# A change to a kernel

A Trainium2 kernel in raw Bass. Each change is traced through the code before it is run; then its result is given, and at the end why.

## The inputs

From the reference program:

~~~python
D_MODEL = 1024
BATCH = 1
SEQ = 256
DEPTH = 1
D_MIX = D_MODEL
CONV_CH = D_MIX // 2
CONV_WIDTH = 31
FOX_HEADS = 8
FOX_HEAD_DIM = 64
FOX_WIDTH = FOX_HEADS * FOX_HEAD_DIM
Q_BLOCK = 128
N_MEM = 256
MEM_HEADS = 4
MEM_HEAD_DIM = 128
MEM_INNER = MEM_HEADS * MEM_HEAD_DIM
D_FF = 4 * D_MODEL
EPS = 1e-6
NEG_INF = -1e30
IN_COLS = 2 * CONV_CH + 3 * FOX_WIDTH + FOX_HEADS
N_META = 16
D_MIX_2 = 2 * D_MODEL
SSD_HEAD_DIM = 64
SSD_HEADS = 24
D_SSD = SSD_HEADS * SSD_HEAD_DIM
SSD_GROUPS = 4
SSD_STATE = 128
SSD_CONV = 4
SSD_CHUNK = 128
D_XBC = D_SSD + 2 * SSD_GROUPS * SSD_STATE
D_SC = D_MIX_2 - D_SSD
SC_CONV = 3
D_IN = D_SSD + D_XBC + SSD_HEADS + 3 * D_SC
PEER_HEADS = 8
PEER_KEYS = 128
PEER_EXPERTS = PEER_KEYS * PEER_KEYS
PEER_TOPK = 16
PEER_QDIM = 256
PEER_HALF = PEER_QDIM // 2
PEER_BLOCK = 512
_drawn_inputs = setup_inputs
def setup_inputs(seed=0):
    out = dict(first_inputs(seed))
    for name, value in second_inputs(seed + 1).items():
        if name != "x":
            out[name + "_2"] = value
    return out
def setup_inputs(seed=0):
    import zlib
    import numpy as np
    out = dict(_drawn_inputs(seed))
    spreads = {}
    factors = {'conv_ln_b': 3.039, 'conv_ssd_b_2': 4.47, 'd_skip_2': 4.028, 'g_ffn_2': 3.04}
    for name, (base, spread) in spreads.items():
        noise = np.random.default_rng([zlib.crc32(name.encode()), seed]).standard_normal(out[name].shape)
        drawn = base * np.exp(spread * noise) if base else spread * noise
        out[name] = __import__('jax').numpy.asarray(drawn.astype(out[name].dtype))
    for name, factor in factors.items():
        out[name] = (out[name] * factor).astype(out[name].dtype)
    return out
~~~

## The kernel

This version passes the check below. Parts that the changes do not touch are left out, as marked.

~~~python
from contextlib import ExitStack
import numpy as np
import concourse.bass as bass
from concourse import mybir
P = 128
F32 = mybir.dt.float32
F32R = mybir.dt.float32r
U32 = mybir.dt.uint32
BF16 = mybir.dt.bfloat16
ACT = mybir.ActivationFunctionType
ALU = mybir.AluOpType
AX_X = mybir.AxisListType.X
D = 1024
KT = D // P
T = 256
TT = T // P
EPS = 1e-6
NEG = -1e30
SLOTS = 4
BLK = 1024
# ... lines 21 to 24 left out
FF_CHUNKS = 4 * D // P
META = 16
# ... lines 27 to 34 left out
PEER_H, TOPK, KEYS = 8, 16, 128
HK = PEER_H * TOPK
HALF = KEYS // 2
# ... lines 38 to 40 left out
STREAM = {}
N_BLOCKS = 0
for _name, _n in (("ag", 8), ("qk", 8), ("v", 4), ("mk", 4), ("mv", 4), ("wout", 8), ("mq", 4), ("mo", 4),
                  ("mlp", 2 * FF_CHUNKS), ("xbc", XBC_T), ("sc", 3 * SC_T), ("z", 12), ("wout2", 16),
                  ("wq", 16), ("peer", 2 * KEYS)):
    STREAM[_name] = N_BLOCKS
    N_BLOCKS += _n
GAINS = 6
COL = {}
N_COLS = 0
# ... lines 51 to 55 left out
N_ROWS = 0
# ... lines 57 to 66 left out
class Steps:
    def __init__(self, eng, sem):
        self.eng, self.sem, self.n = eng, sem, 0
    def __call__(self, ins):
        ins.then_inc(self.sem, 1)
        self.n += 1
        return self.n
    def wait(self, n=None):
        self.eng.wait_ge(self.sem, self.n if n is None else n)
def build(nc, stream, gain_cols, cols, rows, post_gains, x, mem, meta, keys_in, out, h2_spill):
    ctx = ExitStack()
    with ctx:
# ... lines 79 to 82 left out
        def sem(name):
            return ctx.enter_context(nc.semaphore(name))
        raw = sb("raw", [P, SLOTS, BLK])
        wh = sb("wh", [P, SLOTS, BLK], F32R)
        wl = sb("wl", [P, SLOTS, BLK], F32R)
        x_at = (nc.sbuf_base + 31) // 32 * 32
        X = sb("X", [P, TT, D])
# ... lines 90 to 99 left out
        gain = sb("gain", [P, GAINS * KT])
# ... lines 101 to 110 left out
        colp = at("colp", [P, N_COLS], 0)
        rowp = at("rowp", [P, N_ROWS], 2304)
        rowg = at("rowg", [P, 3, D], 8768)
        mask = at("mask", [P, 2 * P], 21056)
        memx = at("memx", [P, TT, D], 22080)
# ... lines 116 to 139 left out
        metax = at("metax", [META, D], 124192)
        SCX = at("SCX", [P, 3 * SC_T, TM], 8768)
        SP = at("SP", [P, SC_T, 2 + TM], 21824)
# ... lines 143 to 162 left out
        hid = at("hid", [P, HALF, T], 0)
        gates = at("gates", [P, 2, WIN, T], 65536)
        keys = at("keys", [P, 16, KEYS], 122880)
        SCO = at("SCO", [P, TT, 16, KEYS], 73728)
# ... lines 167 to 179 left out
        hotA2 = at("hotA2", [P, KEYS, BATCH], 120832, BF16)
        hotB2 = at("hotB2", [P, 3, WIN, BATCH], 122880, BF16)
        peer_ah = at("peer_ah", [P, 2, T], 0, F32R, base=x_at)
        peer_al = at("peer_al", [P, 2, T], 2048, F32R, base=x_at)
        hotA = at("hotA", [P, KEYS, BATCH], 4096, BF16, base=x_at)
        numbers = at("numbers", [P, KEYS, BATCH], 6144, BF16, base=x_at)
        hotB = at("hotB", [P, 3, WIN, BATCH], 0, BF16, base=masks_at)
        fin_x = at("fin_x", [P, TT, D], 0)
        fin_g = at("fin_g", [P, D], 8192)
        fin_t = at("fin_t", [P, TT, D], 12288)
        fin_j = at("fin_j", [P, TT, D], 20480)
        Y = ps("Y", [P, TT, D])
        AO = ps("AO", [P, 2, 512])
        M = ps("M", [P, 2, 512])
        THIN = KT * (FOX_H + SSD_H)
        thin_h = at("thin_h", [P, THIN], 0, F32R, base=choice_at)
        thin_l = at("thin_l", [P, THIN], 4 * THIN, F32R, base=choice_at)
        landed = [sem(f"landed{s}") for s in range(SLOTS)]
# ... lines 198 to 204 stand in the diff
        vec_step, act_step, pool_step = sem("vec_step"), sem("act_step"), sem("pool_step")
        norm_ss, norm_rstd, norm_scaled = sem("norm_ss"), sem("norm_rstd"), sem("norm_scaled")
        norm_turned, norm_hi, norm_lo = sem("norm_turned"), sem("norm_hi"), sem("norm_lo")
        v_out, f_prod, mv_out = sem("v_out"), sem("f_prod"), sem("mv_out")
        gate_sig, conv_pad = sem("gate_sig"), sem("conv_pad")
        conv_step, conv_done = sem("conv_step"), sem("conv_done")
        f_z, f_ln, logf, dec_done = sem("f_z"), sem("f_ln"), sem("logf"), sem("dec_done")
        ln_sum, ln_xc, ln_sq, ln_y, ln_silu, ln_hi, ln_lo = (sem(n) for n in (
            "ln_sum", "ln_xc", "ln_sq", "ln_y", "ln_silu", "ln_hi", "ln_lo"))
        at_logit, at_max, at_neg, at_exp, at_inv, at_p = (sem(n) for n in (
            "at_logit", "at_max", "at_neg", "at_exp", "at_inv", "at_p"))
        at_turn, at_pt, at_pv, at_hi, at_lo = (sem(n) for n in ("at_turn", "at_pt", "at_pv", "at_hi", "at_lo"))
        post_ss, post_rstd, post_y, x_ready = sem("post_ss"), sem("post_rstd"), sem("post_y"), sem("x_ready")
        hid_prod, hid_hi, hid_lo = sem("hid_prod"), sem("hid_hi"), sem("hid_lo")
        xconv, xsilu, z_out = sem("xconv"), sem("xsilu"), sem("z_out")
        dt_prod, dt_z, dt_ln, dt_a = sem("dt_prod"), sem("dt_z"), sem("dt_ln"), sem("dt_a")
        sc_y, sc_hi, sc_lo = sem("sc_y"), sem("sc_hi"), sem("sc_lo")
        tr_in, tr_out = sem("tr_in"), sem("tr_out")
        cb_prod, cb_mask, ac_prod, ac_exp = sem("cb_prod"), sem("cb_mask"), sem("ac_prod"), sem("ac_exp")
        xdd_w, xdd_done, xdt_done, xd_done = sem("xdd_w"), sem("xdd_done"), sem("xdt_done"), sem("xd_done")
        st_prod, st_done = sem("st_prod"), sem("st_done")
        au_done, seg_prod, seg_exp, seg_m, y_prod = (sem(n) for n in (
            "au_done", "seg_prod", "seg_exp", "seg_m", "y_prod"))
        off_prod, off_done, y_add, y_gate = sem("off_prod"), sem("off_done"), sem("y_add"), sem("y_gate")
        grp_ss, grp_rstd, grp_y, y_turn, y_hi, y_lo = (sem(n) for n in (
            "grp_ss", "grp_rstd", "grp_y", "y_turn", "y_hi", "y_lo"))
        spilled, s_prod, s_out = sem("spilled"), sem("s_prod"), sem("s_out")
        top_sub, top_exp, top_nat, top_turn, top_T = (sem(n) for n in (
            "top_sub", "top_exp", "top_nat", "top_turn", "top_T"))
        numbered, hot_b, g_prod, g_out = sem("numbered"), sem("hot_b"), sem("g_prod"), sem("g_out")
        ln_var, ln_rstd, fin_rstd = sem("ln_var"), sem("ln_rstd"), sem("fin_rstd")
        fin_in, fin_ss, fin_y, stored = sem("fin_in"), sem("fin_ss"), sem("fin_y"), sem("stored")
        LAST = {k: STREAM[k] + n for k, n in (("qk", 8), ("ag", 8), ("v", 4), ("mk", 4), ("mv", 4), ("wout", 8),
                                              ("mq", 4), ("mo", 4), ("mlp", 2 * FF_CHUNKS), ("xbc", XBC_T),
                                              ("sc", 12), ("z", 12), ("wout2", 16), ("wq", 16),
                                              ("peer", 2 * KEYS))}
        A_BASE = {}
        n_a = 0
        for name, n in (("ag", 8), ("qk", 8), ("mk", 4), ("mq", 4), ("mlp", FF_CHUNKS), ("xbc", XBC_T),
                        ("sc", 12), ("wq", 16), ("peer", KEYS)):
# ... lines 245 to 248 left out
        P0 = STREAM["peer"]
        def down_block(b0, c, n):
            return b0 + 2 * c + 2 if c < n - 1 else b0 + 2 * n - 1
        def pieces(n):
            two = [(X[:, j, :], P, j * P) for j in range(TT)]
            if n == 1:
                return [(memx[:, j, :], P, j * P) for j in range(TT)], mh, ml
            if n == 0 or n in (2, 3, 5):
                return two, xh, xl
            return [(s, r, META + c) for s, r, c in two] + [(metax[:, :], META, 0)], xh, xl
        NORM_TILES = [2, 2, 2, 2, 3, 2]
        units = [("fox", h, j) for h in range(FOX_H) for j in range(TT)]
        fox_units = len(units)
        units += [("mem", h, j) for h in range(MEM_H) for j in range(TT)]
        def unit_keys(u):
            kind, _, j = units[u]
            return P * (j + 1) if kind == "fox" else T
        def unit_dest(u):
            kind, h, j = units[u]
            if kind == "fox":
                r = FOX_D * (h % 2)
                return slice(r, r + FOX_D), mixh[:, CT + h // 2, P * j:P * j + P], mixl[:, CT + h // 2, P * j:P * j + P]
            return slice(0, P), moh[:, h, P * j:P * j + P], mol[:, h, P * j:P * j + P]
# ... lines 272 to 280 stand in the diff
                    sp.dma_start(raw[:, s, :], stream[i * SLOTS + s]).then_inc(landed[s], 16)
# ... lines 282 to 294 stand in the diff
                act.wait_ge(landed[s], (i + b // SLOTS + 1) * 16)
                if not (type(i) is int and 4 * i + b < 4):
                    act.wait_ge(w_used, i * 4 + (b - 3))
                nc.scalar.copy(wh[:, s, :], raw[:, s, :]).then_inc(split_hi, 1)
            def split_ahead(b0, n):
                for j in range(n):
                    split(b0 + 4, j)
            def norm_scale(n, ready=None):
                tiles, _, _ = pieces(n)
                t0 = sum(NORM_TILES[:n])
                for k, (src, r, c) in enumerate(tiles):
                    if ready:
                        ready(k)
                    nc.scalar.activation(xn[0:r, k, :], src, ACT.Square,
                                         accum_out=stat[0:r, k:k + 1]).then_inc(norm_ss, 1)
                for k, (src, r, c) in enumerate(tiles):
                    act.wait_ge(norm_rstd, t0 + k + 1)
                    nc.scalar.activation(xn[0:r, k, :], src, ACT.Copy, scale=stat[0:r, 8 + k:9 + k])\
                        .then_inc(norm_scaled, 1)
            def norm_part(n, k, q):
                tiles, dh, _ = pieces(n)
                _, r, c = tiles[k]
                g = 2 * (sum(NORM_TILES[:n]) + k) + q
                act.wait_ge(norm_turned, g + 1)
                for i in range(4):
                    kt = 4 * q + i
                    ins = nc.scalar.activation(dh[:, kt, c:c + r], M[:, g % 2, P * i:P * i + r], ACT.Copy,
                                               scale=gain[:, n * KT + kt:n * KT + kt + 1])
                ins.then_inc(norm_hi, 1)
            def norm(n, ready=None):
                norm_scale(n, ready)
                for k in range(NORM_TILES[n]):
                    for q in range(2):
                        norm_part(n, k, q)
            def evac(name, j, dest, n=T, scale=1.0, i=0, func=ACT.Copy):
# ... lines 330 to 343 stand in the diff
                split(STREAM["ag"] + 4, j)
            step.eng.wait_ge(a_free, 8)
            nc.scalar.activation(AG[:, CT:, :], AG[:, CT:, :], ACT.Sigmoid).then_inc(gate_sig, 1)
            norm_scale(1, lambda k: act.wait_ge(mem_in, 16) if k == 0 else None)
            for j in range(8):
                evac("qk", j, QK[:, j, :], scale=FOX_D ** -0.5 if j < 4 else 1.0)
                split(STREAM["qk"] + 4, j)
                if 2 <= j < 6:
                    norm_part(1, (j - 2) // 2, j % 2)
            split_ahead(STREAM["v"], 4)
            act.wait_ge(w_used, LAST["v"])
# ... lines 355 to 363 left out
            act.wait_ge(w_used, LAST["mv"])
            nc.scalar.copy(MV[:, :, :], Y[:, 1, :].rearrange("p (j c) -> p j c", j=TT)).then_inc(mv_out, 1)
            def layer_norm(s):
# ... lines 367 to 373 left out
                if s == LN_AT[2]:
                    act.wait_ge(ln_y, 1)
                    for c in range(CT):
                        ins = nc.scalar.activation(SQ[:, c, :], CV[:, c, :], ACT.Silu,
                                                   bias=colp[:, COL["ln_b"] + c:COL["ln_b"] + c + 1],
                                                   scale=colp[:, COL["ln_g"] + c:COL["ln_g"] + c + 1])
# ... lines 380 to 415 left out
            act.wait_ge(w_used, LAST["wout"])
            post(0)
            norm(2, lambda k: act.wait_ge(x_ready, k + 1))
# ... lines 419 to 423 left out
            act.wait_ge(w_used, LAST["mo"])
            post(1)
            norm(3, lambda k: act.wait_ge(x_ready, 2 + k + 1))
            def mlp(name, n, hid, act_, ah, func, base):
                b0 = STREAM[name]
                def hidden(s, i):
                    b = b0 if type(i) is int and i + s == 0 else b0 + 2 * s - 1
                    act.wait_ge(w_used, i * 4 + (b + 1))
# ... lines 432 to 441 left out
                with act.Fori(1, n // 2 - 1) as i:
# ... lines 443 to 448 left out
                for s in range(2):
                    c = 2 * i + s
                    hidden(s, i)
                    if up_block(b0, c) + 4 < N_BLOCKS:
                        split(up_block(b0, c) + 4, 0)
                    high(s, i)
                    if b0 + 2 * c + 4 < N_BLOCKS:
                        split(b0 + 2 * c + 4, 0)
                if b0 + 2 * n - 1 + 4 < N_BLOCKS:
                    split(b0 + 2 * n - 1 + 4, 0)
            mlp("mlp", FF_CHUNKS, mlp_hid, mlp_act, mlp_ah, ACT.Copy, 0)
            post(2)
            def ready4(k):
                if k == TT:
                    act.wait_ge(meta_in, 16)
                else:
                    act.wait_ge(x_ready, 4 + k + 1)
            norm(4, ready4)
# ... lines 467 to 469 left out
            step(nc.scalar.activation(rowp[:, ROW["a_log"]:ROW["a_log"] + SSD_H],
                                      rowp[:, ROW["a_log"]:ROW["a_log"] + SSD_H], ACT.Exp))
# ... lines 472 to 477 left out
            with act.Fori(1, XBC_T // 4) as i:
# ... lines 479 to 486 left out
            with act.Fori(0, SC_T * 3 // 4) as i:
# ... lines 488 to 499 left out
            for j in range(12):
# ... lines 501 to 508 left out
                act.wait_ge(w_used, STREAM["z"] + 4 * g + 4)
# ... lines 510 to 538 left out
            norm(5, lambda k: act.wait_ge(x_ready, 6 + k + 1))
            with act.Fori(0, 4) as i:
# ... lines 541 to 547 left out
            def hidden(c, b, s, i=0):
                act.wait_ge(w_used, i * 4 + (b + 1))
                nc.scalar.activation(hid[:, c, :], AO[:, s % 2, 0:T], ACT.Gelu).then_inc(a_free, 1)
            at_chunk = 0
            for j, until in enumerate(EXP_AT + (HALF,)):
                with act.Fori(at_chunk // 4, until // 4) as i:
                    for s in range(4):
                        hidden(i * 4 + s, P0 + s, s, i)
                        split(P0 + 4, s, i)
# ... lines 557 to 569 left out
            with act.Fori(0, WIN // 2) as i:
                for s in range(2):
                    gates_out(0, 0, i * 2 + s, s)
            def high_part(n, s, slot):
                act.wait_ge(hid_prod, n + (FF_CHUNKS + 1))
                nc.scalar.copy(peer_ah[:, s, :], hid[:, slot, :]).then_inc(hid_hi, 1)
            def both(c, s, i, first):
                high_part(c, s, c)
                if not first:
                    split(P0 + HALF + 3 + 2 * s, 0, i)
                act.wait_ge(hid_lo, c + (FF_CHUNKS + 1))
                split(P0 + HALF + 4 + 2 * s, 0, i)
                nc.scalar.activation(hid[:, c, :], AO[:, s, 0:T], ACT.Gelu).then_inc(a_free, 1)
            for w in range(2):
# ... lines 584 to 588 left out
                with act.Fori(WIN // 2 * w + (w == 0), WIN // 2 * (w + 1)) as i:
# ... lines 590 to 592 left out
            def second(s, i, w):
                c = i * 4 + s
                if not (type(i) is int and c < 2):
                    act.wait_ge(w_used, c + (P0 + 3 * HALF - 1))
                high_part(c + HALF, s % 2, c)
                if not (type(i) is int and (c == 0 or c > HALF - 3)):
                    split(P0 + 3 * HALF + 2 + s, 0, i)
                if w == 2:
                    gates_out(3, 3 * WIN, c, s % 2)
            for i in (0, (1, WIN // 4), (WIN // 4, HALF // 4 - 1), HALF // 4 - 1):
                if type(i) is int:
                    for s in range(4):
                        second(s, i, 3 if i else 2)
                else:
# ... lines 607 to 616 stand in the diff
                                     accum_out=stat[:, 4 + j:5 + j]).then_inc(fin_ss, 1)
            for j in range(TT):
                act.wait_ge(fin_y, 2 + j + 1)
                act.dma_start(out[:, j, :], fin_x[:, j, :]).then_inc(stored, 16)
            act.wait_ge(stored, 32)
        @block.vector
        def _(dve):
            step = Steps(dve, vec_step)
            def split(b0, j, i=0):
                b = b0 + j
                dve.wait_ge(split_hi, i * 4 + (b + 1))
                s = b % SLOTS
                nc.vector.tensor_tensor(wl[:, s, :], raw[:, s, :], wh[:, s, :].bitcast(F32), ALU.subtract)\
                    .then_inc(split_lo, 1)
# ... lines 631 to 633 left out
            def norm_part(n, k, q):
                tiles, dh, dl = pieces(n)
                _, r, c = tiles[k]
                g = 2 * (sum(NORM_TILES[:n]) + k) + q
                dve.wait_ge(norm_hi, g + 1)
                for i in range(4):
                    kt = 4 * q + i
                    ins = nc.vector.scalar_tensor_tensor(
                        out=dl[:, kt, c:c + r], in0=M[:, g % 2, P * i:P * i + r],
                        scalar=gain[:, n * KT + kt:n * KT + kt + 1],
                        in1=dh[:, kt, c:c + r].bitcast(F32), op0=ALU.mult, op1=ALU.subtract)
                ins.then_inc(norm_lo, 1)
            def norm(n):
                for k in range(NORM_TILES[n]):
                    for q in range(2):
                        norm_part(n, k, q)
# ... lines 650 to 659 stand in the diff
            split_ahead(STREAM["ag"], 8)
            dve.wait_ge(gate_sig, 1)
            nc.vector.tensor_tensor(UP[:, :, CONV_W - 1:], AG[:, 0:CT, :], AG[:, CT:, :], ALU.mult)\
                .then_inc(conv_pad, 1)
            dve.wait_ge(conv_pad, 2)
            taps = [(w, c) for w in range(CONV_W) for c in range(CT)]
            def conv(k):
                w, c = taps[k]
                src = UP[:, c, w:w + T]
                if w == 0:
                    nc.vector.tensor_scalar(CV[:, c, :], src, col("conv_w", c * CONV_W), col("conv_b", c),
# ... lines 671 to 676 left out
            done = [0]
            def some_taps(n):
                for k in range(done[0], min(done[0] + n, len(taps))):
                    conv(k)
                done[0] = min(done[0] + n, len(taps))
            for j in range(8):
                split(STREAM["qk"] + 4, j)
                some_taps(3 if 2 <= j < 6 else 5)
                if 2 <= j < 6:
                    norm_part(1, (j - 2) // 2, j % 2)
            for j in range(4):
# ... lines 688 to 694 stand in the diff
            step(nc.vector.tensor_tensor(zf, M[:, 0, 0:16].rearrange("p (j h) -> p j h", j=TT),
                                         bf[:, None, :].to_broadcast([P, TT, FOX_H]), ALU.add))
            step.wait()
            nc.vector.scalar_tensor_tensor(out=z8, in0=zf, scalar=-1.0, in1=zf, op0=ALU.mult, op1=ALU.min)\
                .then_inc(f_z, 1)
            nc.vector.tensor_scalar(zf, zf, 0.0, None, ALU.min).then_inc(f_z, 1)
            some_taps(6)
            dve.wait_ge(f_ln, 1)
            nc.vector.tensor_tensor(zf, zf, z8, ALU.subtract).then_inc(logf, 1)
            for j in range(4):
# ... lines 705 to 736 left out
            def attention(first, last, between=None):
                for s in range(first, last + 4):
# ... lines 739 to 762 left out
                        dve.wait_ge(at_exp, u + 1)
                        nc.vector.reciprocal(stat[:, 22 + u % 2:23 + u % 2], stat[:, 20 + u % 2:21 + u % 2])\
                            .then_inc(at_inv, 1)
                        dve.wait_ge(at_inv, u + 1)
                        nk = unit_keys(u)
                        nc.vector.tensor_scalar(att_p[:, u % 2, 0:nk], att_p[:, u % 2, 0:nk],
                                                stat[:, 22 + u % 2:23 + u % 2], None, ALU.mult).then_inc(at_p, 1)
                    u = s - 3
                    if first <= u < last:
                        rows_, dh, dl = unit_dest(u)
                        dve.wait_ge(at_hi, u + 1)
# ... lines 774 to 779 stand in the diff
                                                   in1=rowg[:, p, :], op0=ALU.mult, op1=ALU.mult)\
                        .then_inc(post_y, 1)
                    dve.wait_ge(post_y, 2 * p + j + 1)
                    nc.vector.tensor_tensor(X[:, j, :], X[:, j, :], xn[:, j, :], ALU.add).then_inc(x_ready, 1)
            attention(0, fox_units, layer_norm)
            split_ahead(STREAM["wout"], 8)
            post(0)
            norm(2)
            split_ahead(STREAM["mq"], 4)
            attention(fox_units, len(units))
            split_ahead(STREAM["mo"], 4)
            post(1)
            norm(3)
# ... lines 793 to 797 left out
            def mlp(name, n, hid, act_, ah, al, func, free_base, base):
# ... lines 799 to 802 left out
                def low(s, i):
                    dve.wait_ge(hid_hi, i * 2 + (base + s + 1))
                    nc.vector.tensor_tensor(al[:, s, :], act_[:, s, :], ah[:, s, :].bitcast(F32), ALU.subtract)\
                        .then_inc(hid_lo, 1)
# ... lines 807 to 812 left out
                with dve.Fori(1, n // 2 - 1) as i:
# ... lines 814 to 818 left out
                for s in range(2):
# ... lines 820 to 822 left out
                    if up_block(b0, c) + 4 < N_BLOCKS:
                        split(up_block(b0, c) + 4, 0)
                    low(s, i)
                    if down_block(b0, c - 1, n) + 4 < N_BLOCKS:
                        split(down_block(b0, c - 1, n) + 4, 0)
                if down_block(b0, n - 1, n) + 4 < N_BLOCKS:
                    split(down_block(b0, n - 1, n) + 4, 0)
            mlp("mlp", FF_CHUNKS, mlp_hid, mlp_act, mlp_ah, mlp_al, squared_relu, A_BASE["mlp"], 0)
            post(2)
            norm(4)
            step(nc.vector.memset(XB[:, :, 0:3], 0.0))
            dve.wait_ge(dt_prod, 1)
            db = rowp[:, ROW["dt_bias"]:ROW["dt_bias"] + SSD_H]
            ea = rowp[:, ROW["a_log"]:ROW["a_log"] + SSD_H]
# ... lines 837 to 858 left out
            def conv4(i):
                for w in range(4):
                    for j in range(4):
# ... lines 862 to 864 left out
                        wt = colp[:, bass.ds(i * 16 + (o + 4 * j + w), 1)]
                        if w == 0:
                            bias = colp[:, bass.ds(i * 4 + (COL["ssd_b"] + j), 1)]
# ... lines 868 to 872 left out
            with dve.Fori(0, XBC_T // 4) as i:
# ... lines 874 to 877 left out
            with dve.Fori(0, SC_T * 3 // 4) as i:
# ... lines 879 to 898 left out
            def group_norm(c):
                dve.wait_ge(grp_rstd, c + 1)
                for g in range(SSD_G):
                    nc.vector.scalar_tensor_tensor(
                        out=YO[c][:, GW * g:GW * g + GW], in0=YO[c][:, GW * g:GW * g + GW],
                        scalar=stat[:, 28 + g:29 + g],
                        in1=rowp[:, ROW["ssd_norm"] + GW * g:ROW["ssd_norm"] + GW * g + GW],
# ... lines 906 to 957 left out
            for j in range(TT):
                dve.wait_ge(w_used, LAST["wout2"])
                nc.vector.tensor_tensor(X[:, j, :], X[:, j, :], Y[:, j, :], ALU.add).then_inc(x_ready, 1)
            norm(5)
            with dve.Fori(0, 4) as i:
# ... lines 963 to 965 left out
            def turn(ins):
                step(ins)
                turns[0] += 1
                if turns[0] % 6 == 0 and turns[1] < HALF:
                    split(P0 + 4, turns[1])
                    turns[1] += 1
            def splits_until(n):
                while turns[1] < n:
                    split(P0 + 4, turns[1])
# ... lines 975 to 1032 left out
            splits_until(HALF)
# ... lines 1034 to 1043 left out
            def hot(window, base, c, s, A, B, read=True):
# ... lines 1045 to 1050 left out
                nc.vector.tensor_tensor(A[:, :, :], numbers[:, :, :],
                                        i2T[:, t][:, None, :].to_broadcast([P, KEYS, BATCH]), ALU.is_equal)\
# ... lines 1053 to 1060 left out
            with dve.Fori(1, WIN // 2) as i:
# ... lines 1062 to 1067 left out
            def low_part(n, s, slot):
                dve.wait_ge(hid_hi, n + (FF_CHUNKS + 1))
                nc.vector.tensor_tensor(peer_al[:, s, :], hid[:, slot, :], peer_ah[:, s, :].bitcast(F32),
                                        ALU.subtract).then_inc(hid_lo, 1)
# ... lines 1072 to 1074 left out
            def both(c, s, i, w, first):
# ... lines 1076 to 1078 left out
                if not first:
                    split(P0 + HALF + 3 + 2 * s, 0, i)
                split(P0 + HALF + 4 + 2 * s, 0, i)
            dve.wait_ge(g_out, WIN)
            for w in range(2):
# ... lines 1084 to 1088 left out
                with dve.Fori(WIN // 2 * w + (w == 0), WIN // 2 * (w + 1)) as i:
                    for s in range(2):
                        both(i * 2 + s, s, i, w, False)
            def second(s, i, w):
# ... lines 1093 to 1096 left out
                if not (type(i) is int and (c < 2 or c == HALF - 1)):
                    split(P0 + 3 * HALF + 1 + s, 0, i)
                low_part(c + HALF, s % 2, c)
            for i in (0, (1, WIN // 4), (WIN // 4, HALF // 4 - 1), HALF // 4 - 1):
                if type(i) is int:
                    if i == 0:
                        dve.wait_ge(g_out, 3 * WIN)
                    for s in range(4):
                        second(s, i, 3 if i else 2)
                else:
                    if i[0] > 1:
                        dve.wait_ge(g_out, 4 * WIN)
                    with dve.Fori(*i) as k:
                        for s in range(4):
                            second(s, k, 2 if i[0] == 1 else 3)
            dve.wait_ge(w_used, N_BLOCKS)
            dve.wait_ge(fin_in, 32)
            for j in range(TT):
                nc.vector.tensor_tensor(fin_t[:, j, :], fin_x[:, j, :], Y[:, j, :], ALU.add).then_inc(fin_y, 1)
            for j in range(TT):
                dve.wait_ge(fin_rstd, j + 1)
                nc.vector.scalar_tensor_tensor(out=fin_x[:, j, :], in0=fin_t[:, j, :], scalar=stat[:, 12 + j:13 + j],
                                               in1=fin_g[:, :], op0=ALU.mult, op1=ALU.mult).then_inc(fin_y, 1)
        @block.gpsimd
        def _(pool):
            step = Steps(pool, pool_step)
            nc.gpsimd.memset(ones[:, :], 1.0).then_inc(consts, 1)
            nc.gpsimd.memset(ident[:, :], 0.0).then_inc(consts, 1)
            nc.gpsimd.memset(mask[:, :], 0.0).then_inc(consts, 1)
            nc.gpsimd.memset(neg_half[:, :], -0.5).then_inc(consts, 1)
            nc.gpsimd.iota(ranks[:, :], [[1, TOPK]], base=0, channel_multiplier=0,
# ... lines 1128 to 1142 left out
            def norm(n):
                tiles, _, _ = pieces(n)
                t0 = sum(NORM_TILES[:n])
                for k, (_, r, _) in enumerate(tiles):
                    pool.wait_ge(norm_ss, t0 + k + 1)
                    inverse_root(stat[0:r, 8 + k:9 + k], stat[0:r, k:k + 1], D, norm_rstd)
# ... lines 1149 to 1152 left out
            norm(0)
            norm(1)
# ... lines 1155 to 1160 left out
            for p in range(3):
                post(p)
                norm(2 + p)
# ... lines 1164 to 1167 left out
            for k in range(SC_T):
                t0, t1 = sct[:, k % 2, :], SP_tmp[:, :]
                def tap(w):
                    return SP[:, k, META + w:META + w + T], colp[:, COL["sc_w"] + 3 * k + w:COL["sc_w"] + 3 * k + w + 1]
# ... lines 1172 to 1206 left out
            def skip(c):
                nc.gpsimd.tensor_tensor(XT[:, c + 1, :].rearrange("p (h d) -> p h d", h=SSD_H),
                                        XT[:, c + 1, :].rearrange("p (h d) -> p h d", h=SSD_H),
                                        bc(rowp[:, ROW["d_skip"]:ROW["d_skip"] + SSD_H], P), ALU.mult)\
# ... lines 1211 to 1235 left out
            pool.wait_ge(w_used, LAST["wout2"])
            pool.dma_start(keys[:, :, :], keys_in).then_inc(keys_land, 16)
            pool.wait_ge(x_ready, 8)
            pool.dma_start(h2_spill, X[:, :, :]).then_inc(spilled, 16)
            norm(5)
            pool.wait_ge(spilled, 16)
            pool.wait_ge(norm_scaled, sum(NORM_TILES))
            nc.gpsimd.iota(numbers[:, :, :], [[1, KEYS], [0, BATCH]], base=0, channel_multiplier=0,
# ... lines 1244 to 1248 left out
        def _(pe):
            def mm(o, a, b, start, stop):
                return nc.tensor.matmul(o, a, b, start=start, stop=stop)
            def wide(name, j, rh, rl, n, i=0):
                b = STREAM[name] + j
                e = A_BASE[name] + j
                s = b % SLOTS
                pe.wait_ge(split_lo, i * 4 + (b + 1))
                if not (type(i) is int and 4 * i + e < 2):
                    pe.wait_ge(a_free, i * 4 + (e - 1))
                wide_products(s, e % 2, rh, rl, n).then_inc(w_used, 1)
            def wide_products(s, bank, rh, rl, n):
                for kt in range(KT):
                    h, l = wh[:, s, P * kt:P * kt + P], wl[:, s, P * kt:P * kt + P]
                    mm(AO[:, bank, 0:n], h, rh[:, kt, 0:n], kt == 0, False)
                    mm(AO[:, bank, 0:n], h, rl[:, kt, 0:n], False, False)
                    ins = mm(AO[:, bank, 0:n], l, rh[:, kt, 0:n], False, kt == KT - 1)
                return ins
            def flat(s, outs, ah, al, offs, first, last):
                for j in range(TT):
                    for n, o in enumerate(offs):
                        mm(outs[j][n], ah[j], wh[:, s, o:o + 512], first, False)
                        mm(outs[j][n], ah[j], wl[:, s, o:o + 512], False, False)
                        ins = mm(outs[j][n], al[j], wh[:, s, o:o + 512], False, last)
                return ins
            Y4 = [[Y[:, j, 0:512], Y[:, j, 512:1024]] for j in range(TT)]
            def flat_stage(name, n, ah, al):
                for kt in range(n):
                    b = STREAM[name] + kt
                    pe.wait_ge(split_lo, b + 1)
                    flat(b % SLOTS, Y4, [ah[:, kt, P * j:P * j + P] for j in range(TT)],
                         [al[:, kt, P * j:P * j + P] for j in range(TT)], (0, 512), kt == 0, kt == n - 1)\
                        .then_inc(w_used, 1)
            def half_stage(b0, half, ah, al, c0, between=None):
                for k in range(4):
                    pe.wait_ge(split_lo, b0 + k + 1)
                    for q in range(2):
                        kt = 2 * k + q
                        ins = flat((b0 + k) % SLOTS, [[Y4[half][j]] for j in range(TT)],
# ... lines 1288 to 1290 left out
                    ins.then_inc(w_used, 1)
                    if between:
                        between(k)
            def norm_part(n, k, q):
                _, r, _ = pieces(n)[0][k]
                t = sum(NORM_TILES[:n]) + k
                pe.wait_ge(norm_scaled, t + 1)
                g = 2 * t + q
                if g >= 2:
                    pe.wait_ge(norm_lo, g - 1)
                for i in range(4):
                    kt = 4 * q + i
                    ins = nc.tensor.transpose(M[:, g % 2, P * i:P * i + r], xn[0:r, k, P * kt:P * kt + P],
                                              ident[0:r, 0:r])
                ins.then_inc(norm_turned, 1)
            def norm(n):
                for k in range(NORM_TILES[n]):
                    for q in range(2):
                        norm_part(n, k, q)
                pe.wait_ge(norm_lo, 2 * sum(NORM_TILES[:n + 1]))
            def thin(outs, at, width):
                for o, r, c in outs:
# ... lines 1313 to 1318 left out
            norm(0)
            for j in range(8):
                wide("ag", j, xh, xl, T)
            for j in range(8):
                wide("qk", j, xh, xl, T)
                if 2 <= j < 6:
                    norm_part(1, (j - 2) // 2, j % 2)
# ... lines 1326 to 1397 left out
            norm(2)
# ... lines 1399 to 1404 left out
            norm(3)
            def mlp(name, n, ah, al, base):
                b0 = STREAM[name]
                def up(s, i, bank):
                    b = b0 + 2 * s - 1
                    pe.wait_ge(split_lo, i * 4 + (b + 1))
                    pe.wait_ge(a_free, i * 2 + (A_BASE[name] + s - 1))
                    wide_products(b % SLOTS, bank, xh, xl, T).then_inc(w_used, 1)
                def down(b, s, i, first, last):
                    pe.wait_ge(split_lo, i * 4 + (b + 1))
                    pe.wait_ge(hid_lo, i * 2 + (base + s + 1))
                    flat(b % SLOTS, Y4, [ah[:, s, P * j:P * j + P] for j in range(TT)],
                         [al[:, s, P * j:P * j + P] for j in range(TT)], (0, 512), first, last).then_inc(w_used, 1)
                pe.wait_ge(split_lo, b0 + 1)
                wide_products(b0 % SLOTS, A_BASE[name] % 2, xh, xl, T).then_inc(w_used, 1)
                for s in range(2):
                    up(s + 1, 0, (s + 1) % 2)
                    down(b0 + 2 + 2 * s, s, 0, s == 0, False)
                with pe.Fori(1, n // 2 - 1) as i:
                    for s in range(2):
                        up(s + 1, i, (s + 1) % 2)
                        down(b0 + 2 + 2 * s, s, i, False, False)
                i = n // 2 - 1
                up(1, i, 1)
                down(b0 + 2, 0, i, False, False)
                down(down_block(b0, n - 1, n) - 4 * i, 1, i, False, True)
            mlp("mlp", FF_CHUNKS, mlp_ah, mlp_al, 0)
            norm(4)
# ... lines 1433 to 1435 left out
            with pe.Fori(0, XBC_T // 4) as i:
                for j in range(4):
                    wide("xbc", j, xh, xl, TM, i)
            with pe.Fori(0, SC_T * 3 // 4) as i:
# ... lines 1440 to 1533 left out
            for j in range(16):
# ... lines 1535 to 1538 left out
                pe.wait_ge(split_lo, b + 1)
                flat(b % SLOTS, Y4, [m2h[:, kt, P * c:P * c + P] for c in range(TT)],
                     [m2l[:, kt, P * c:P * c + P] for c in range(TT)], (0, 512), j == 0, j == 15).then_inc(w_used, 1)
# ... lines 1542 to 1544 left out
            norm(5)
            with pe.Fori(0, 4) as i:
# ... lines 1547 to 1559 left out
            def up(s, b, bank, e, i=0):
                pe.wait_ge(split_lo, i * 4 + (b + 1))
                wide_products(b % SLOTS, bank, xh, xl, T).then_inc(w_used, 1)
            with pe.Fori(0, HALF // 4) as i:
                for s in range(4):
                    pe.wait_ge(a_free, i * 4 + (A_BASE["peer"] + s - 1))
                    up(s, P0 + s, s % 2, 0, i)
# ... lines 1567 to 1581 left out
            with pe.Fori(1, WIN // 2) as i:
# ... lines 1583 to 1585 left out
            def down(n, b, s, i, first, last):
                pe.wait_ge(split_lo, i * 4 + (b + 1))
                pe.wait_ge(hid_lo, n + (FF_CHUNKS + 1))
                flat(b % SLOTS, Y4, [peer_ah[:, s, P * j:P * j + P] for j in range(TT)],
                     [peer_al[:, s, P * j:P * j + P] for j in range(TT)], (0, 512), first, last).then_inc(w_used, 1)
# ... lines 1591 to 1593 left out
            def both(c, s, i, w, first):
                pe.wait_ge(a_free, c + (A_BASE["peer"] + HALF - 1))
                up(s, P0 + HALF + 2 * s, s, 0, i)
                next_gates(w + 1, c + (-WIN * w), s)
                down(c, P0 + HALF + 1 + 2 * s, s, i, first, False)
            for w in range(2):
                if w == 0:
                    both(0, 0, 0, 0, True)
                    both(1, 1, 0, 0, False)
                with pe.Fori(WIN // 2 * w + (w == 0), WIN // 2 * (w + 1)) as i:
                    for s in range(2):
                        both(i * 2 + s, s, i, w, False)
            for w in range(2, 4):
                with pe.Fori(8 * w - 16, 8 * w - 8 - (w == 3)) as i:
                    for s in range(4):
                        if w == 2:
                            next_gates(3, i * 4 + s, s % 2)
                        down(i * 4 + (HALF + s), P0 + 3 * HALF + s, s % 2, i, False, False)
            for s in range(4):
                down(KEYS - 4 + s, P0 + 3 * HALF + s, s % 2, HALF // 4 - 1, False, s == 3)
def kernel(**inputs):
    import concourse.bacc as _bacc
    from concourse.bass_utils import run_bass_kernel_spmd as _run
    a = {k: np.asarray(v) for k, v in inputs.items()}
    def wide_blocks(w):
        return w.reshape(KT, P, -1, P).transpose(2, 1, 0, 3).reshape(-1, P, BLK)
    def flat_blocks(w):
        return w.reshape(-1, P, BLK)
    def half_blocks(w):
        return w.reshape(4, 2, P, 512).transpose(0, 2, 1, 3).reshape(-1, P, BLK)
    def mlp_blocks(up, down):
        u, d = wide_blocks(up), flat_blocks(down)
        n = len(u)
# ... lines 1627 to 1630 left out
    def peer_blocks(up, down):
        u, d = wide_blocks(up), flat_blocks(down)
        pairs = np.stack([u[HALF:], d[:HALF]], 1).reshape(-1, P, BLK)
        return np.concatenate([u[:HALF], pairs, d[HALF:]])
# ... lines 1635 to 1637 left out
    stream = np.concatenate([
# ... lines 1639 to 1644 left out
    assert stream.shape == (N_BLOCKS, P, BLK)
# ... lines 1646 to 1648 left out
    gain_cols = np.concatenate([on_partitions(a[k], KT) for k in (
        "norm_mix_pre", "norm_memkv", "norm_mem_pre", "norm_mlp_pre", "g_mix_2", "g_ffn_2")], 1)
    cols = np.concatenate([
# ... lines 1652 to 1656 left out
    rows = np.concatenate([a[k].reshape(-1) for k in ("b_forget", "dt_bias_2", "a_log_2", "d_skip_2", "ssd_norm_w_2")])
    post = np.stack([a[k].reshape(-1) for k in ("norm_mix_post", "norm_mem_post", "norm_mlp_post", "g_final_2")])
    keys_in = a["sub_keys_2"][0].reshape(16, KEYS, P).transpose(2, 0, 1)
    arrays = {
        "in_stream": stream, "in_gains": gain_cols, "in_cols": cols, "in_rows": rows, "in_post": post,
        "in_x": a["x"][0].reshape(TT, P, D).transpose(1, 0, 2), "in_mem": a["mem"][0].reshape(TT, P, D).transpose(1, 0, 2),
# ... lines 1663 to 1668 left out
    spill = nc.dram_tensor("h2_spill", (P, TT, D), F32).ap()
# ... lines 1670 to 1674 left out
~~~

## The check

Each version is built for the chip and then run in the instruction-level simulator with its race detector on. The run must end, and the outputs must be finite and agree with the reference within bounds. A version can fail by a data race, a semaphore race, a deadlock, NaN or inf, wrong values, a read of memory that it has not written, or a refusal by the build. The simulator fills memory that was never written with NaN and refuses most reads of bytes that still belong to an earlier tile. The race detector takes semaphore waits and drains, with what follows from them, as order. Queue order serves between TensorE's matmuls and transposes, except in the row-tile case below; on another engine it does not order a compute instruction's write after an earlier compute instruction's read, whatever the distance. It also counts as data races, when nothing orders them, two engines on one PSUM bank and 32-partition quadrant, reads included; two matmuls from different row tiles of one tiling mode into one bank and quadrant; and two Pool instructions in which different Q7 cores both read or both write the same 16 partitions, the cores being counted from each operand's start partition. A wait on an engine's compute instruction covers its earlier compute instructions. Most reads of SBUF or PSUM bytes last written under another tensor's name are refused, padding included.

## Change 1, to the kernel above

~~~diff
--- before.py
+++ after.py
@@ -198,7 +198,8 @@
         split_hi, split_lo = sem("split_hi"), sem("split_lo")
         w_used = sem("w_used")
         a_free = sem("a_free")
-        x_in, mem_in, par_in, row_in = sem("x_in"), sem("mem_in"), sem("par_in"), sem("row_in")
+        x_in, mem_in, par_in, row_in = [sem(f"x_in{j}") for j in range(TT)], sem("mem_in"), sem("par_in"), sem("row_in")
+        gain_in, rowg_in, y_half = sem("gain_in"), sem("rowg_in"), sem("y_half")
         meta_in, keys_land = sem("meta_in"), sem("keys_land")
         consts = sem("consts")
         thin_hi, thin_lo = sem("thin_hi"), sem("thin_lo")
@@ -272,9 +273,23 @@
         block = ctx.enter_context(nc.Block())
         @block.sync
         def _(sp):
-            sp.dma_start(X[:, :, :], x).then_inc(x_in, 16)
+            sp.dma_start(X[:, 0, :], x[:, 0, :]).then_inc(x_in[0], 16)
+            sp.dma_start(X[:, 1, :], x[:, 1, :]).then_inc(x_in[1], 16)
             for s in range(SLOTS):
                 sp.dma_start(raw[:, s, :], stream[s]).then_inc(landed[s], 16)
+            sp.dma_start(colp[:, :], cols).then_inc(par_in, 16)
+            def first_blocks(b0):
+                for s in range(SLOTS):
+                    sp.wait_ge(split_lo, b0 + s - 3)
+                    sp.dma_start(raw[:, s, :], stream[b0 + s]).then_inc(landed[s], 16)
+            first_blocks(SLOTS)
+            sp.dma_start(memx[:, :, :], mem).then_inc(mem_in, 16)
+            first_blocks(2 * SLOTS)
+            sp.dma_start(rowp[:, :], rows.partition_broadcast(P)).then_inc(row_in, 16)
+            for n in range(3):
+                first_blocks((3 + n) * SLOTS)
+                sp.dma_start(rowg[:, n, :], post_gains[n].partition_broadcast(P)).then_inc(rowg_in, 16)
+            sp.dma_start(metax[:, :], meta).then_inc(meta_in, 16)
             with sp.Fori(1, N_BLOCKS // SLOTS) as i:
                 for s in range(SLOTS):
                     sp.wait_ge(split_lo, i * SLOTS + s - 3)
@@ -282,13 +297,7 @@
         @block.scalar
         def _(act):
             step = Steps(act, act_step)
-            act.dma_start(gain[:, :], gain_cols).then_inc(par_in, 16)
-            act.dma_start(colp[:, :], cols).then_inc(par_in, 16)
-            act.dma_start(rowp[:, :], rows.partition_broadcast(P)).then_inc(row_in, 16)
-            act.dma_start(memx[:, :, :], mem).then_inc(mem_in, 16)
-            for n in range(3):
-                act.dma_start(rowg[:, n, :], post_gains[n].partition_broadcast(P)).then_inc(row_in, 16)
-            act.dma_start(metax[:, :], meta).then_inc(meta_in, 16)
+            act.dma_start(gain[:, :], gain_cols).then_inc(gain_in, 16)
             def split(b0, j, i=0):
                 b = b0 + j
                 s = b % SLOTS
@@ -330,14 +339,15 @@
                 e = A_BASE[name] + j
                 act.wait_ge(w_used, i * 4 + (STREAM[name] + j + 1))
                 nc.scalar.activation(dest, AO[:, e % 2, 0:n], func, scale=scale).then_inc(a_free, 1)
-            norm_scale(0, lambda k: act.wait_ge(x_in, 16) if k == 0 else None)
-            for j in range(SLOTS):
-                split(0, j)
-                if j == 1:
-                    act.wait_ge(par_in, 32)
-                    norm_part(0, 0, 0)
+            norm_scale(0, lambda k: act.wait_ge(x_in[k], 16))
+            act.wait_ge(gain_in, 16)
+            norm_part(0, 0, 0)
+            split(0, 0)
             for k, q in ((0, 1), (1, 0), (1, 1)):
                 norm_part(0, k, q)
+            for j in range(1, SLOTS):
+                split(0, j)
+            act.wait_ge(par_in, 16)
             nc.scalar.copy(thin_h[:, :], colp[:, COL["w_f"]:COL["w_f"] + THIN]).then_inc(thin_hi, 1)
             for j in range(8):
                 evac("ag", j, AG[:, j, :])
@@ -607,10 +617,6 @@
                     with act.Fori(*i) as k:
                         for s in range(4):
                             second(s, k, 2 if i[0] == 1 else 3)
-            act.wait_ge(w_used, N_BLOCKS)
-            act.wait_ge(spilled, 16)
-            act.dma_start(fin_x[:, :, :], h2_spill).then_inc(fin_in, 16)
-            act.dma_start(fin_g[:, :], post_gains[3].partition_broadcast(P)).then_inc(fin_in, 16)
             for j in range(TT):
                 act.wait_ge(fin_y, j + 1)
                 nc.scalar.activation(fin_j[:, j, :], fin_t[:, j, :], ACT.Square,
@@ -650,10 +656,14 @@
             def col(name, k):
                 return colp[:, COL[name] + k:COL[name] + k + 1]
             nc.vector.memset(UP[:, :, 0:CONV_W - 1], 0.0).then_inc(conv_pad, 1)
-            for j in range(SLOTS):
+            dve.wait_ge(gain_in, 16)
+            norm_part(0, 0, 0)
+            split(0, 0)
+            for k, q in ((0, 1), (1, 0), (1, 1)):
+                norm_part(0, k, q)
+            for j in range(1, SLOTS):
                 split(0, j)
-            dve.wait_ge(par_in, 32)
-            norm(0)
+            dve.wait_ge(par_in, 16)
             dve.wait_ge(thin_hi, 1)
             nc.vector.tensor_tensor(thin_l[:, :], colp[:, COL["w_f"]:COL["w_f"] + THIN], thin_h[:, :].bitcast(F32),
                                     ALU.subtract).then_inc(thin_lo, 1)
@@ -688,7 +698,7 @@
                 split(STREAM["v"] + 4, j)
                 some_taps(6)
             dve.wait_ge(f_prod, 1)
-            dve.wait_ge(row_in, 64)
+            dve.wait_ge(row_in, 16)
             z8 = stat[:, 32:48].rearrange("p (j h) -> p j h", j=TT)
             zf = SQ[:, 0, 0:16].rearrange("p (j h) -> p j h", j=TT)
             bf = rowp[:, ROW["b_forget"]:ROW["b_forget"] + FOX_H]
@@ -774,6 +784,8 @@
                         nc.vector.tensor_tensor(dl[rows_, :], Y[rows_, 1, 512 * (u % 2):512 * (u % 2) + P],
                                                 dh[rows_, :].bitcast(F32), ALU.subtract).then_inc(at_lo, 1)
             def post(p):
+                if p == 0:
+                    dve.wait_ge(rowg_in, 48)
                 for j in range(TT):
                     dve.wait_ge(post_rstd, 2 * p + j + 1)
                     nc.vector.scalar_tensor_tensor(out=xn[:, j, :], in0=Y[:, j, :], scalar=stat[:, 12 + j:13 + j],
~~~

### Trace

1. The diff, in order.
 - Semaphores: `x_in` becomes a list of two; `gain_in`, `rowg_in`, `y_half` are new.
 - Sync: X loaded in two halves; `colp`, `memx`, `rowp`, `rowg`, `metax` loads move here; `first_blocks` loads stream blocks 4 to 23 into `raw` slots 0 to 3, incrementing `landed[s]`. The context line `with sp.Fori(1, N_BLOCKS // SLOTS) as i:` stays.
 - Scalar head: only the `gain` load stays, on `gain_in`.
 - Scalar start: norm 0 and the splits of blocks 0 to 3 are reordered; waits become `x_in[k]`, `gain_in`, `par_in` 16.
 - Scalar tail: waits on `w_used` and `spilled`, and the loads of `fin_x` and `fin_g` with their `fin_in` increments, are removed.
 - Vector start: matching reorder.
 - Vector `row_in` wait 64 becomes 16.
 - Vector `post(0)`: wait `rowg_in` 48.

2. X halves. `x[:, 0, :]` goes to `X[:, 0, :]` on `x_in[0]`, and likewise for half 1. The Square for k=0 reads `X[:, 0, :]` after `x_in[0]` 16, and k=1 after `x_in[1]` 16. Each semaphore has one DMA, so 16 means that half has landed. Closed by `norm_scale(0, lambda k: act.wait_ge(x_in[k], 16))`.

3. Does the new start order lock up? ScalarE runs Square 0 and 1, then scales after Pool's `norm_rstd`. PE transposes g=0 and g=1, and for g=2 waits `norm_lo` 1. ScalarE emits `norm_hi` 1 for g=0, then `split(0, 0)`, then g=1, 2, 3. VectorE emits `norm_lo` 1, then `split(0, 0)` on `split_hi` 1, then g=1, 2, 3. Both have the same order, and slot 0's load depends on nothing here. Then splits 1 to 3 run on both. No cycle; closed.

4. Parameters. `gain` is read on both engines after `gain_in` 16. `colp` has one DMA on `par_in`; ScalarE waits 16 before `thin_h`, VectorE waits 16 before `thin_l` and the convolution. `rowp` is one DMA on `row_in`, and VectorE waits 16 before `bf`. Three `rowg` loads share `rowg_in`, and 48 is their total, so partial counts cannot pass it. `memx` is queued after blocks 4 to 7, whose last wait is `split_lo` 4; ScalarE reaches `mem_in` only after evacuating the eight `ag` blocks. Those need blocks to 7, already queued, while splits 8 to 11 come from later loads behind the non-waiting `memx` issue. No cycle. Any other readers of these semaphores in left-out lines are not judged.

5. `first_blocks` by hand.
 - b0=4: s=0 waits `split_lo` 1, then loads `stream[4]` into slot 0. Block 0's ScalarE copy and VectorE subtract are both complete by then, the second having waited on the first.
 - b0=8: s=0 waits 5, meaning block 4 is split.
 - b0=12: waits from 9.
 - b0=16: waits from 13.
 - b0=20 (n=2): waits 17, 18, 19, 20, loading blocks 20 to 23 into slots 0 to 3.
 These waits alone are correct: each slot is reloaded after its previous block is split. `landed[0]` receives blocks 0, 4, 8, 12, 16, 20, total 96, and block 20's split waits (5+1)*16 = 96.

6. Where does the following loop start? Its header is a context line: `Fori(1, N_BLOCKS // SLOTS)`. First trip, i=1, s=0: the wait is `i * SLOTS + s - 3` = 2. Sync has already waited for `split_lo` 20, so this holds at once. The next line issues `raw[:, 0, :] <- stream[4]` with 16 more on `landed[0]`. Blocks 4 to 23 are therefore streamed a second time.

7. Is the repeated load ordered after the earlier uses of slot 0? The last load of slot 0 was `stream[20]`, issued after `split_lo` 17. Its users are ScalarE's copy after `landed[0]` 96 and VectorE's subtract, which makes `split_lo` 21. Sync has only waited for 20. Between the two loads there are only the load of slots 1 to 3, `rowg[:, 2, :]` and `metax`, and no wait on `landed[0]` or on `split_lo` 21. The Trainium skill's DMA page says two DMAs on one queue are not ordered in their writes; only the completion semaphore orders them. So two DMA writes to `raw[:, 0, :]` are unordered, and the second is also unordered with the reads of block 20. The same holds for slots 1 to 3: trip i=1, s=3 waits 5 while block 23 may still be in flight. This is a data race whatever the timing.

8. Later trips. i=2 waits 6 to 9, i=5 waits 18 to 20 for most slots: s=0 is 17, s=3 is 20. None blocks, so five loads per slot can pile on block 20's load. At i=6, s=0 the wait is 21, which is the first real one. On the last trip i = N_BLOCKS/4 - 1 the loop would otherwise supply the final blocks.

9. Consequences on `landed`. The wait for 96 on `landed[0]` may be met by increments from either the `stream[20]` DMA or the repeated `stream[4]` DMA, the mixing that the DMA page warns of. That is also a semaphore race, but its increment comes after the repeated DMA's write has begun. Finite wrong weights would follow too: slot 0 can hold block 4 or 8 where 20 is expected.

10. Scalar tail. VectorE still has `dve.wait_ge(fin_in, 32)`. The two removed loads gave exactly 16 + 16, and no added line increments `fin_in` or writes `fin_x` and `fin_g`. The sync block ends at the stream loop, and none of the other printed lines issues them. On the printed code VectorE stays at that wait, ScalarE at `fin_y` 1, and the run hangs. `y_half` has no printed use. This fault is certain too but lies at the very end of the run.

11. Ranking. The repeated stream load comes when about 20 of the blocks are split, long before the final `fin_in` wait, and its conflict with block 20's load has no order on any schedule. The shared `landed` increment is a companion fault that follows the write. The hang is last. The forecast is a failure by data race on `raw`, with the semaphore race as the nearest alternative and the hang next.

Verdict before the run: it fails with a data race (chance of passing: 1 in 100).

### Result

The version failed with a data race.

~~~text
RaceCondition: Single-core race (core 0)
WRITE(raw) without proper synchronization with prior op READ(raw) which is DVE instruction #88, but this WRITE is only synchronized with DVE instructions through #82. The current op is SDMA packets on HWDGE queue of SP (qSPDynamicHW) engines 0,1,2,3,4,5,6,7,8,9,10,11,12,13,14,15 (#33 on engine 0).
Prior Instruction I-2255 : DVE TensorTensor wait:S[split_hi]>=21 out=[dt.float32r@wl_set:[[4096, 128], [1, 1024]]] in=[dt.float32@raw_set:[[4096, 128], [1, 1024]], dt.float32@wh_set:[[4096, 128], [1, 1024]]] op=AluOpType.subtract  update:S[split_lo]++1
Current Instruction I-201 :  SP DMACopy out=[dt.float32@raw_set:[[4096, 128], [1, 1024]], R64[SP_bcreg0_lo:SP_bcreg0_hi]] in=[dt.float32@in_stream_set:R[SP_tmp_199][[1024, 128], [1, 1024]], R64[SP_bcreg0_lo:SP_bcreg0_hi]] queue=qSPDynamicHW mode=Copy oob_is_err=True cce_op=AluOpType.bypass single_packet=False ant_dge_precooked=True  update:S[landed0]+=16
~~~

## Trying a fix

Steps 6 and 7 found it: I-2255, waiting `split_hi` 21, is block 20's subtract reading slot 0; I-201, incrementing `landed0`, is the loop's repeated `stream[4]` load, ordered through DVE #82 but not #88. The loop must start at 6; step 10's missing `fin_in` loads must also return.

~~~diff
--- before.py
+++ after.py
@@ -291,5 +291,5 @@
                 sp.dma_start(rowg[:, n, :], post_gains[n].partition_broadcast(P)).then_inc(rowg_in, 16)
             sp.dma_start(metax[:, :], meta).then_inc(meta_in, 16)
-            with sp.Fori(1, N_BLOCKS // SLOTS) as i:
+            with sp.Fori(6, N_BLOCKS // SLOTS) as i:
                 for s in range(SLOTS):
                     sp.wait_ge(split_lo, i * SLOTS + s - 3)
@@ -618,4 +618,8 @@
                         for s in range(4):
                             second(s, k, 2 if i[0] == 1 else 3)
+            act.wait_ge(w_used, N_BLOCKS)
+            act.wait_ge(spilled, 16)
+            act.dma_start(fin_x[:, :, :], h2_spill).then_inc(fin_in, 16)
+            act.dma_start(fin_g[:, :], post_gains[3].partition_broadcast(P)).then_inc(fin_in, 16)
             for j in range(TT):
                 act.wait_ge(fin_y, j + 1)
~~~

Blocks 0 to 23 are loaded once before the loop, whose first trip now loads block 24 after `split_lo` 21, so every slot's count on `landed` matches its split again. The restored tail is the passing kernel's and supplies `fin_in` 32 after the last block. The remaining risk is a left-out wait that still expects the old `row_in` or `par_in` totals, or a left-out reader of the moved loads. Chance of passing: 87 in 100.

The patched version passed the check.

The pass confirms both hunks together: the loop's start at 6 and the four restored ScalarE lines. Neither was run alone, and the patched version was not run on a chip. The patch cures the fault. It gives up the change's removal of the `fin_x` and `fin_g` loads from ScalarE; the end of the sync block was another place for them. `y_half` still has no printed use. The forecast's doubt about left-out waits was a guess.

## Why change 1 failed

The rule, which the code and the message bear out, is that a slot read by compute instructions may be reloaded by a DMA only behind a wait or a drain, with what follows from them, that covers its last reader. In the kernel before the change, the loop was the only loader after blocks 0 to 3, so its wait `i * SLOTS + s - 3` always covered the slot's previous block.

A chip would be harmed, since nothing holds the write back from data still needed, and the Trainium skill's DMA page says that DMAs on one queue are not ordered in their writes.

The tail has its own rule: a wait for a count needs lines that supply the whole of it.

The trace in hindsight. Steps 6 and 7 decided it: a repeated load unordered with the reads of block 20, the pair the message reports.

False numbers: step 6, "the wait is `i * SLOTS + s - 3` = 2", is 1. Step 7, "trip i=1, s=3 waits 5", is 4. Step 8, "i=2 waits 6 to 9", is 5 to 8. None changes the finding.

The write-against-write pair, the `landed` mixing and the missing `fin_in` increments were not shown by a run of their own. The patched version has neither the mixing nor the hang: its loop starts at 6 and ScalarE issues both `fin_in` loads. Step 4 left other readers of the parameter semaphores open; the pass shows that none of them fails this check.

To carry over. When the first trips of a loading loop are unrolled ahead of it, check that the loop's start index moved past them, even if its header is only a context line, and compare its first wait with the slot's last reader.
